# Attention-phase filler work: projections stored in halves through a small strip, a reordered item list, and gates tied to the group number

A Trainium2 kernel in Tile, reviewed for correctness before it was run.

## The reference

~~~python
import math
import jax, jax.numpy as jnp
from jax import lax
import numpy as np
D_MODEL = 1024
BATCH = 1
SEQ = 1024
DEPTH = 1
CHUNK = 64
A_HEADS = 8
A_DK = 128
A_DV = 128
A_CONV = 4
A_W = A_HEADS * A_DV
B_HEADS = 16
B_DH = 64
B_W = B_HEADS * B_DH
B_PREV_CHUNKS = 8
B_MAX_REL = 256
B_REL_SIZE = CHUNK - 1 + B_MAX_REL + 1
D_FF = 2816
FFN_CONV = 3
N_BRANCHES = 2
IN_SPLITS = (3 * A_W, 4 * A_W, 4 * A_W + A_HEADS, 4 * A_W + 2 * A_HEADS,
             4 * A_W + 2 * A_HEADS + B_W, 4 * A_W + 2 * A_HEADS + 2 * B_W,
             4 * A_W + 2 * A_HEADS + 3 * B_W)
IN_COLS = 4 * A_W + 2 * A_HEADS + 3 * B_W + N_BRANCHES * D_MODEL
DEEPNORM_ALPHA = (2.0 * DEPTH) ** 0.25
DEEPNORM_BETA = (8.0 * DEPTH) ** -0.25
LN_EPS = 1e-5
RMS_EPS = 1e-6
L2_EPS = 1e-6
NEG_INF = -1e30
kernel_name = "hybrid_deltanet_bandattn_convffn_deepnorm_adaln"
def layernorm(x, g, b):
    xf = x.astype(jnp.float32)
    mu = jnp.mean(xf, axis=-1, keepdims=True)
    var = jnp.mean(jnp.square(xf - mu), axis=-1, keepdims=True)
    y = (xf - mu) * lax.rsqrt(var + LN_EPS) * g.astype(jnp.float32) + b.astype(jnp.float32)
    return y.astype(x.dtype)
def causal_dwconv(x, w):
    k_width, ch = w.shape
    return lax.conv_general_dilated(
        x, w[:, None, :].astype(x.dtype), window_strides=(1,), padding=[(k_width - 1, 0)],
        dimension_numbers=("NWC", "WIO", "NWC"), feature_group_count=ch)
def l2norm(x):
    return x * lax.rsqrt(jnp.sum(jnp.square(x), axis=-1, keepdims=True) + L2_EPS)
def chunk_gated_delta_rule(q, k, v, g, beta):
    b_, s_, h_, dk = q.shape
    dv = v.shape[-1]
    n_chunks = s_ // CHUNK
    def to_chunks(t):
        return t.reshape(b_, n_chunks, CHUNK, h_, -1).transpose(0, 1, 3, 2, 4)
    q, k, v = to_chunks(q), to_chunks(k), to_chunks(v)
    g = g.reshape(b_, n_chunks, CHUNK, h_).transpose(0, 1, 3, 2)
    beta = beta.reshape(b_, n_chunks, CHUNK, h_).transpose(0, 1, 3, 2)
    g = jnp.cumsum(g, axis=-1)
    causal = jnp.tril(jnp.ones((CHUNK, CHUNK), dtype=bool))
    strict = jnp.tril(jnp.ones((CHUNK, CHUNK), dtype=bool), k=-1)
    diff = g[..., :, None] - g[..., None, :]
    decay = jnp.where(causal, jnp.exp(jnp.where(causal, diff, 0.0)), 0.0)
    k_beta = k * beta[..., None]
    v_beta = v * beta[..., None]
    a_low = jnp.where(strict, jnp.einsum("bnhid,bnhjd->bnhij", k_beta, k) * decay, 0.0)
    eye = jnp.eye(CHUNK, dtype=jnp.float32)
    rhs = jnp.concatenate([v_beta, k_beta * jnp.exp(g)[..., None]], axis=-1)
    sol = lax.linalg.triangular_solve(a_low + eye, rhs, left_side=True, lower=True,
                                      unit_diagonal=True)
    u = sol[..., :dv]
    w = sol[..., dv:]
    qk = jnp.where(causal, jnp.einsum("bnhid,bnhjd->bnhij", q, k) * decay, 0.0)
    def step(state, inp):
        q_n, k_n, u_n, w_n, qk_n, g_n = inp
        v_new = u_n - jnp.einsum("bhck,bhkv->bhcv", w_n, state)
        o_n = (jnp.einsum("bhck,bhkv->bhcv", q_n * jnp.exp(g_n)[..., None], state)
               + jnp.einsum("bhij,bhjv->bhiv", qk_n, v_new))
        g_last = g_n[..., -1]
        k_dec = k_n * jnp.exp(g_last[..., None] - g_n)[..., None]
        state = state * jnp.exp(g_last)[..., None, None] + jnp.einsum("bhck,bhcv->bhkv", k_dec, v_new)
        return state, o_n
    xs = tuple(jnp.moveaxis(t, 1, 0) for t in (q, k, u, w, qk, g))
    state0 = jnp.zeros((b_, h_, dk, dv), jnp.float32)
    _, o = lax.scan(step, state0, xs)
    return o.transpose(1, 0, 3, 2, 4).reshape(b_, s_, h_, dv)
def gated_deltanet(qkv, z, beta_raw, a_raw, conv_w, a_log, dt_bias, norm_w):
    b_, s_, _ = qkv.shape
    qkv = jax.nn.silu(causal_dwconv(qkv, conv_w))
    q, k, v = jnp.split(qkv.astype(jnp.float32), 3, axis=-1)
    q = l2norm(q.reshape(b_, s_, A_HEADS, A_DK)) * (A_DK ** -0.5)
    k = l2norm(k.reshape(b_, s_, A_HEADS, A_DK))
    v = v.reshape(b_, s_, A_HEADS, A_DV)
    beta = jax.nn.sigmoid(beta_raw.astype(jnp.float32))
    g = -jnp.exp(a_log.astype(jnp.float32)) * jax.nn.softplus(
        a_raw.astype(jnp.float32) + dt_bias.astype(jnp.float32))
    o = chunk_gated_delta_rule(q, k, v, g, beta)
    o = o * lax.rsqrt(jnp.mean(jnp.square(o), axis=-1, keepdims=True) + RMS_EPS)
    o = o * norm_w.astype(jnp.float32) * jax.nn.silu(z.astype(jnp.float32).reshape(b_, s_, A_HEADS, A_DV))
    return o.reshape(b_, s_, A_W).astype(qkv.dtype)
def chunk_band_attention(q, k, v, rel_bias):
    b_, s_, h_, dh = q.shape
    n_chunks = s_ // CHUNK
    pad = B_PREV_CHUNKS * CHUNK
    band = (B_PREV_CHUNKS + 1) * CHUNK
    k_pad = jnp.pad(k, ((0, 0), (pad, 0), (0, 0), (0, 0)))
    v_pad = jnp.pad(v, ((0, 0), (pad, 0), (0, 0), (0, 0)))
    qi = np.arange(CHUNK)[:, None]
    kj = np.arange(band)[None, :]
    dist = pad + qi - kj
    idx = np.clip(dist, -(CHUNK - 1), B_MAX_REL) + (CHUNK - 1)
    bias = rel_bias.astype(jnp.float32)[:, idx]
    key_chunk = jnp.arange(band) // CHUNK
    scale = dh ** -0.5
    def one_chunk(n):
        q_n = lax.dynamic_slice_in_dim(q, n * CHUNK, CHUNK, axis=1)
        k_n = lax.dynamic_slice_in_dim(k_pad, n * CHUNK, band, axis=1)
        v_n = lax.dynamic_slice_in_dim(v_pad, n * CHUNK, band, axis=1)
        valid = (n - B_PREV_CHUNKS + key_chunk) >= 0
        s = jnp.einsum("bqhd,bkhd->bhqk", q_n, k_n).astype(jnp.float32) * scale + bias
        s = jnp.where(valid, s, NEG_INF)
        p = jax.nn.softmax(s, axis=-1).astype(v.dtype)
        return jnp.einsum("bhqk,bkhd->bqhd", p, v_n)
    out = lax.map(one_chunk, jnp.arange(n_chunks))
    return out.transpose(1, 0, 2, 3, 4).reshape(b_, s_, h_ * dh)
def setup_inputs(seed: int = 0) -> dict:
    key = jax.random.key(seed)
    ks = jax.random.split(key, 24)
    def nrm(k, shape, scale):
        return jax.random.normal(k, shape, jnp.float32) * scale
    L = DEPTH
    x = nrm(ks[0], (BATCH, SEQ, D_MODEL), 1.0)
    c = nrm(ks[1], (BATCH, D_MODEL), 1.0)
    w_ada = nrm(ks[2], (L, D_MODEL, 6 * D_MODEL), D_MODEL ** -0.5)
    b_ada = nrm(ks[3], (L, 6 * D_MODEL), 0.02)
    w_in = nrm(ks[4], (L, D_MODEL, IN_COLS), D_MODEL ** -0.5)
    b_gate = nrm(ks[5], (L, N_BRANCHES * D_MODEL), 0.1)
    conv_a = nrm(ks[6], (L, A_CONV, 3 * A_W), A_CONV ** -0.5)
    a_log = jnp.log(jax.random.uniform(ks[7], (L, A_HEADS), jnp.float32, minval=1.0, maxval=16.0))
    dt = jnp.exp(jax.random.uniform(ks[8], (L, A_HEADS), jnp.float32,
                                    minval=math.log(1e-3), maxval=math.log(1e-1)))
    dt_bias = dt + jnp.log(-jnp.expm1(-dt))
    norm_a = 1.0 + nrm(ks[9], (L, A_DV), 0.05)
    rel_bias = nrm(ks[10], (L, B_HEADS, B_REL_SIZE), 0.2)
    w_branch_a = nrm(ks[11], (L, A_W, D_MODEL), A_W ** -0.5)
    w_branch_b = nrm(ks[12], (L, B_W, D_MODEL), B_W ** -0.5)
    w_o = nrm(ks[13], (L, D_MODEL, D_MODEL), DEEPNORM_BETA * D_MODEL ** -0.5)
    ln1_g = 1.0 + nrm(ks[14], (L, D_MODEL), 0.05)
    ln1_b = nrm(ks[15], (L, D_MODEL), 0.02)
    w_up = nrm(ks[16], (L, D_MODEL, 2 * D_FF), D_MODEL ** -0.5)
    conv_ffn = nrm(ks[17], (L, FFN_CONV, 2 * D_FF), FFN_CONV ** -0.5)
    b_conv_ffn = nrm(ks[18], (L, 2 * D_FF), 0.02)
    w_down = nrm(ks[19], (L, D_FF, D_MODEL), DEEPNORM_BETA * D_FF ** -0.5)
    ln2_g = 1.0 + nrm(ks[20], (L, D_MODEL), 0.05)
    ln2_b = nrm(ks[21], (L, D_MODEL), 0.02)
    return {"x": x, "c": c, "w_ada": w_ada, "b_ada": b_ada, "w_in": w_in, "b_gate": b_gate,
            "conv_a": conv_a, "a_log": a_log, "dt_bias": dt_bias, "norm_a": norm_a,
            "rel_bias": rel_bias, "w_branch_a": w_branch_a, "w_branch_b": w_branch_b, "w_o": w_o,
            "ln1_g": ln1_g, "ln1_b": ln1_b, "w_up": w_up, "conv_ffn": conv_ffn,
            "b_conv_ffn": b_conv_ffn, "w_down": w_down, "ln2_g": ln2_g, "ln2_b": ln2_b}
def reference(x, c, w_ada, b_ada, w_in, b_gate, conv_a, a_log, dt_bias, norm_a, rel_bias,
              w_branch_a, w_branch_b, w_o, ln1_g, ln1_b, w_up, conv_ffn, b_conv_ffn, w_down,
              ln2_g, ln2_b):
    b_, s_, d_ = x.shape
    c_act = jax.nn.silu(c)
    for l in range(DEPTH):
        mod = (c_act @ w_ada[l] + b_ada[l])[:, None, :]
        shift_t, scale_t, gate_t, shift_f, scale_f, gate_f = jnp.split(mod, 6, axis=-1)
        h = x * (1.0 + scale_t) + shift_t
        proj = h @ w_in[l]
        qkv_a, z_a, beta_raw, a_raw, q_b, k_b, v_b, gates = jnp.split(proj, IN_SPLITS, axis=-1)
        o_a = gated_deltanet(qkv_a, z_a, beta_raw, a_raw, conv_a[l], a_log[l], dt_bias[l], norm_a[l])
        o_b = chunk_band_attention(q_b.reshape(b_, s_, B_HEADS, B_DH),
                                   k_b.reshape(b_, s_, B_HEADS, B_DH),
                                   v_b.reshape(b_, s_, B_HEADS, B_DH), rel_bias[l])
        gate_a, gate_b = jnp.split(jax.nn.sigmoid(gates + b_gate[l]), N_BRANCHES, axis=-1)
        merged = gate_a * (o_a @ w_branch_a[l]) + gate_b * (o_b @ w_branch_b[l])
        mix = merged @ w_o[l]
        x = layernorm(DEEPNORM_ALPHA * x + gate_t * mix, ln1_g[l], ln1_b[l])
        h = x * (1.0 + scale_f) + shift_f
        u = causal_dwconv(h @ w_up[l], conv_ffn[l]) + b_conv_ffn[l]
        u_gate, u_val = jnp.split(u, 2, axis=-1)
        ffn = (jax.nn.silu(u_gate) * u_val) @ w_down[l]
        x = layernorm(DEEPNORM_ALPHA * x + gate_f * ffn, ln2_g[l], ln2_b[l])
    return x
_drawn_inputs = setup_inputs
def setup_inputs(seed=0):
    import zlib
    import numpy as np
    out = dict(_drawn_inputs(seed))
    spreads = {}
    factors = {'b_ada': 3.365,
     'b_gate': 8.0,
     'norm_a': 6.548,
     'rel_bias': 8.0,
     'ln1_b': 2.762,
     'b_conv_ffn': 8.0,
     'ln2_b': 2.756}
    for name, (base, spread) in spreads.items():
        noise = np.random.default_rng([zlib.crc32(name.encode()), seed]).standard_normal(out[name].shape)
        drawn = base * np.exp(spread * noise) if base else spread * noise
        out[name] = __import__('jax').numpy.asarray(drawn.astype(out[name].dtype))
    for name, factor in factors.items():
        out[name] = (out[name] * factor).astype(out[name].dtype)
    return out
~~~

## The kernel before

This version passed the check below.

Parts that the change does not touch are left out, as marked.

~~~python
import math
from contextlib import ExitStack, contextmanager, nullcontext
import concourse.bass as bass
import concourse.tile as tile
from concourse import mybir
from concourse.masks import make_identity
from concourse._compat import with_exitstack
F32 = mybir.dt.float32
F32R = mybir.dt.float32r
AF = mybir.ActivationFunctionType
ALU = mybir.AluOpType
AX = mybir.AxisListType
PSUM = bass.MemoryType.PSUM
DRAM = bass.MemoryType.DRAM
P = 128
S = 1024
D = 1024
NK = 8
NT = 8
HA = 8
HB = 16
ALPHA = 2.0 ** 0.25
LN_EPS = 1e-5
RMS_EPS = 1e-6
L2_EPS = 1e-6
NEG = -1e30
PF = 0
PC = 2000
NB = {}
RB = 3
WB = 3
LAG0 = 2
PTR = 0
G0 = 3
HM = 3
GA = (3, 2, 2, 2, 2, 2, 1)
INV0, INV00, INVS, OUT0, OUTS, TAIL0 = 38,180,14,14,8,10
WA, WB0 = 9, 10
EP = (4,12)
OL = (1,3,5)
PO = ((1, 5, 2, 3, 7, 6, 4), (1, 5, 2, 3, 7, 6, 4))
ED = ((4,0),(5,0),(5,1),(6,0))
MS = 6
LP = (2, 10, 5, 6, 14)
FILL = (120, 124, 123, 121, 110, 128, 150, 110)
SHARE = (0.17, 0.28, 0.33, 0.22)
TS = (0,1,2)
PL = (0,1,2,3)
XM = (0,2,4,6,7)
XP = (0,2)
_T, _E0, _E1 = ([f"{n}{i}" for i in range(m)] for n, m in (("T", 4), ("A", 7), ("B", 7)))
def _at(group, step_, n, first=0):
    return tuple((group, first + step_ * i) for i in range(n))
OB = (*_T, *_E0[0::2], *_E1[0:4], *_at("GO", 1024, 4))
MA = (_E1[5], _E1[6], _E0[1], _E0[3], _E0[5], "GT", "SA", "SB")
AT = {
    "wa": (*_E1[0:6], _T[2], _T[3]), "xj": tuple(_E0[2:7]), "h32": (_E1[6], "SA"), "wab": (_E0[0],),
    "acc0": _at("G", 256, 2, 2048), "acc1": _at("G", 512, 2), "v0": _at("G", 128, 4, 2816), "rab": _at("G", 0, 1, 3328), "abt": _at("G", 0, 1, 1024),
    "bb": _at("G", 0, 1, 3456), "mc": _at("G", 2, 4, 3472), "work": ("FT",),
    "tri": _at("C", 0, 1), "tt0": _at("C", 0, 1, 256),
    "hbg": _at("C", 0, 1, 512), "beta": _at("C", 0, 1, 528), "gc": _at("C", 0, 1, 592),
    "eg": _at("C", 0, 1, 656), "al": _at("C", 0, 1, 720), "dtb": _at("C", 0, 1, 728),
    "one": _at("C", 0, 1, 736),
    "tmp": tuple(_T), "dT": _at("G", 0, 1), "fa": _at("G", 0, 1, 1024), "dd": _at("G", 0, 1, 2048),
    "xt": _at("G", 0, 1, 3072), "zd": _at("G", 0, 1, 3584),
    "ft": _at("F", 256, 2), "pr": _at("F", 256, 2, 512), "gt": _at("GG", 512, 2),
    "vn": _at("V", 128, 3), "sn": _at("V", 128, 3, 384), "jk": _at("V", 0, 1, 768),
    **{n: (_E0[i], _E1[i]) for i, n in enumerate(("y0", "y1", "am", "at", "kd", "vs", "sz"))},
    "smss": _at("SM", 16, 2), "smtail": _at("SM", 4, 2, 32),
    **{"sm" + n: _at("SM", 8, 2, 40 + 16 * i)
       for i, n in enumerate(("egl", "kss", "rk", "bk", "bkk", "nbe", "eq", "so", "ro"))},
    "v": (*_T, _E1[5], _E1[6]), "qh": (_E0[0], _E0[4]), "ql": (_E0[1], _E0[5]), "kh": (_E0[2], "GT"),
    "kl": (_E0[3], "SB"), "ob": (_E0[6],), "ph": (_E1[0], _E1[2]), "pl": (_E1[1], _E1[3]),
    "phx": _at("X", 512, 2), "plx": _at("X", 512, 2, 256),
    "bt": _at("GA", 640, 2), "sb": (*_at("GA", 640, 4, 1280), ("FA", 384), ("SE", 0)),
    "ot": (("GA", 3840), ("FA", 0)), "mx": _at("FA", 4, 8, 256),
    "gb": _at("GB", 512, 2), "macc": _at("M", 0, 1),
    "st": _at("ST", 12, 2), "mv": _at("ST", 4, 4, 36), "gtb": (_E1[0],),
    "r": (_E1[3], ("GL", 0)), "x1": _at("GL", 1024, 2, 1024),
    "h2": _at("GL", 0, 1, 3072),
    "t2": ("T0", "T1", "T2", "T3"), "t3": ("A0", "A2", "A4", "A6"), "t4": ("B5", "B6", "A1", "A3"),
    "t2f": (*_at("TE", 512, 2), *_at("TO", 512, 2)),
    "t3f": (*_at("UE", 512, 2), *_at("UO", 512, 2)),
    "wop": ("W3", "W4", "W5", "W6", "W7", "W8", "FT", "B4", "SA"),
    "wop0": ("W3", "W4", "W5", "W6", "W7", "W8", "SA"), "wr": ("W0", "W1", "W2", "GT"),
    "ws": _at("S", 512, 2), "u": _at("U", 512, 2), "cc": ("B0", "B1", "B2"),
    "yy": ("B3", ("GF", 0), ("GF", 1024)), "c5": _at("GF", 512, 2, 2048), "u2": _at("GF", 512, 2, 3072),
    "dop": ("A0", "A2", "A4", "A6", "T0", "T1", "T2", "T3", "W3", "W4", "W5", "W6", "W7", "W8", "FT", "B4",
            *_at("L", 1024, 8)),
    "dwr": ("W0", "W1", "W2", "B5", "B6"), "dgr": (*_at("GR", 512, 2), *_at("GS", 512, 2)),
    "gfb": ("B2",), "gb2": ("B0", "B1"), "gb1": ("SA", "B3"), "sq": ("A1", "A3"),
    "acc": _at("ACC", 1024, 8), "xr": _at("XR", 1024, 4),
}
RINGS = {"d": (0, 1, 2), "c": (3, 4), "m": (5, 6), "i": (7,), "px": (3,), "pm": (4,),
# ... lines 95 to 98 left out
class Pool:
    def __init__(self, pool, bufs):
        self.pool, self.bufs, self.count = pool, bufs, {}
    def tile(self, shape, dtype, *, tag, name, bufs=None):
        n = bufs or self.bufs
        i = self.count.get(tag, 0)
        self.count[tag] = i + 1
        return self.pool.tile(shape, dtype, tag=f"{tag}_{i % n}", name=name, bufs=1)
@contextmanager
def open_pool(tc, name, bufs=1, **kw):
    with tc.tile_pool(name=name, bufs=1, reuse_waits="tile", **kw) as p:
        yield Pool(p, bufs)
@with_exitstack
def hybrid_layer(
# ... lines 113 to 117 left out
):
    nc = tc.nc
    PE, DVE, ACT, POOL, SP = nc.tensor, nc.vector, nc.scalar, nc.gpsimd, nc.sync
    dbg = dbg or {}
    def pool(name, **kw):
        return open_pool(tc, name, **kw)
    def dump(key, src):
        if key in dbg:
            SP.dma_start(dbg[key], src)
    def f(ap):
        return ap.bitcast(F32)
# ... lines 129 to 138 left out
    def split(h, l, src, he, le):
        if he is ACT or isinstance(he, Chain):
            he.copy(h, src)
        else:
            he.tensor_copy(h, src)
        return le.tensor_tensor(l, src, f(h), ALU.subtract).ins
    def load_split(h, l, src, he, le, a=1):
        raw = W.tile([P, 1024], F32, tag="raw", bufs=RB, name=nm("raw"))
        SP.dma_start(raw.rearrange("p (a b) -> p a b", a=a) if a > 1 else raw, src)
        split(h, l, raw, he, le)
    def kview(w, c0, n):
        return w[:, c0:c0 + n].rearrange("(k p) n -> p k n", p=P)
    x2, out2 = x[0], out[0]
    w_ada2, w_in2 = w_ada[0], w_in[0]
    w_up2, w_down2, w_o2 = w_up[0], w_down[0], w_o[0]
    wbr = (w_branch_a[0], w_branch_b[0])
    cst = ctx.enter_context(pool("cst"))
    scr = ctx.enter_context(pool("scr", space=DRAM))
    oa_d = scr.tile([NK, P, S], F32, tag="oa_d", name="oa_d")
    ob_d = scr.tile([NK, P, S], F32, tag="ob_d", name="ob_d")
    x1_d = scr.tile([NT, P, D], F32, tag="x1_d", name="x1_d")
    rel_d = scr.tile([HB, P, 768], F32, tag="rel_d", name="rel_d")
    mod_d = scr.tile([1, 4 * D], F32, tag="mod_d", name="mod_d")
    gcum_d = scr.tile([HA, S], F32, tag="gcum_d", name="gcum_d")
    qk_d = scr.tile([2 * NK, P, S], F32, tag="qk_d", name="qk_d")
    gates_d = scr.tile([2 * NK, P, S], F32, tag="gates_d", name="gates_d")
    ident = cst.tile([P, P], F32, tag="ident", name="ident")
    make_identity(nc, ident)
    mhalf = cst.tile([P, 2 * NT], F32, tag="mhalf", name="mhalf")
    POOL.memset(mhalf, -0.5)
    ones = cst.tile([P, P], F32, tag="ones", name="ones")
    DVE.memset(ones, 1.0)
    VO = {"c": 0, "b_ada": 8, "b_gate": 56, "b_ffn": 72, "conv_a": 116, "norm": 212,
          "ln1g": 213, "ln1b": 221, "conv_f": 229}
    vt = cst.tile([P, 361], F32, tag="vt", name="vt")
    def col(key, i):
        return vt[:, VO[key] + i:VO[key] + i + 1]
    uid = [0]
    def nm(s):
        uid[0] += 1
        return f"{s}_{uid[0]}"
    W = ctx.enter_context(pool("W"))
    hpool = ctx.enter_context(pool("hT"))
    hh = hpool.tile([P, NK, S], F32R, tag="hh", name="hh")
    hl = hpool.tile([P, NK, S], F32R, tag="hl", name="hl")
    slots = ctx.enter_context(pool("slots"))
    banks = ctx.enter_context(tc.tile_pool(name="ps", bufs=1, reuse_waits="tile", space=PSUM))
    turn, groups = {}, {}
    def group(key, slot, n, dtype=F32):
        if slot in ("hh", "hl"):
            groups[key] = hpool.tile([P, n], dtype, tag=slot, name=nm(slot))
        else:
            groups[key] = place(slot, [P, n], dtype, slot)
    def place(at, shape, dtype, name):
        if isinstance(at, str):
            if at[0] == "W":
                i = int(at[1:])
                return W.pool.tile(shape, dtype, tag=f"{('raw', 'wh', 'wl')[i // 3]}_{i % 3}", name=nm(name), bufs=1)
            return slots.tile(shape, dtype, tag=at, name=nm(name))
        v = groups[at[0]][:, at[1]:at[1] + math.prod(shape[1:])]
        if len(shape) == 3:
            v = v.rearrange("p (a b) -> p a b", a=shape[1])
        elif len(shape) == 4:
            v = v.rearrange("p (a b c) -> p a b c", a=shape[1], b=shape[2])
        return v
    def step(ring, seq):
        i = turn.get(ring, 0)
        turn[ring] = i + 1
        return seq[i % len(seq)]
    def ring(key, shape, dtype=F32):
        return place(step(key, AT[key]), shape, dtype, key)
    def pbank(name, ring_):
        b = step("ps_" + ring_, RINGS[ring_])
        return banks.tile([P, 512], F32, tag=f"b{b}", name=name, bufs=1)
# ... lines 213 to 216 left out
    def wblock(src, a, he=ACT, le=POOL):
        wh = W.tile([P, 1024], F32R, tag="wh", bufs=WB, name=nm("wh"))
        wl = W.tile([P, 1024], F32R, tag="wl", bufs=WB, name=nm("wl"))
        load_split(wh, wl, src, he, le, a)
        return (wh.rearrange("p (a b) -> p a b", a=a), wl.rearrange("p (a b) -> p a b", a=a))
    def mm_fm(ps, w, rh, rl, n, ks=range(NK)):
        wh, wl = w
        for k in ks:
            for a, r in ((wh, rh), (wh, rl), (wl, rh)):
                i = PE.matmul(ps, a[:, k, :], r[k][:, 512 * n:512 * n + 512],
                              start=(k == 0 and a is wh and r is rh),
                              stop=(k == NK - 1 and a is wl))
        return i
# ... lines 230 to 244 left out
    csil = cst.tile([P, NK], F32, tag="csil", name="csil")
# ... lines 246 to 261 left out
    GC = 7 * D + 2 * HA
# ... lines 263 to 308 left out
    LEAD, LAG = 2, LAG0
# ... lines 310 to 323 left out
    for j in range(NK):
# ... lines 325 to 331 left out
        for n in range(2):
            N = slice(512 * n, 512 * n + 512)
# ... lines 334 to 360 left out
    for n in range(2):
        N = slice(512 * n, 512 * n + 512)
# ... lines 363 to 420 left out
    B = [slice(32 * i, 32 * i + 32) for i in range(4)]
# ... lines 422 to 427 left out
    def sm(name, n=NT):
        return ring("sm" + name, [P, n])
    def rsq(v, key, n=NT):
        r_ = sm("r" + key, n)
        POOL.tensor_tensor(r_, v, mhalf[:, 0:n], ALU.pow)
# ... lines 433 to 441 left out
    lane = Lane()
    def project(ps, w, n):
        for k in range(NK):
            for a, r in ((w[0], hhk), (w[0], hlk), (w[1], hhk)):
# ... lines 446 to 456 left out
    class Conv:
        def __init__(self, h, m):
# ... lines 459 to 462 left out
            self.tail = sm("tail", 3)
        def half(self, n):
            N, ti, tail, yf = slice(512 * n, 512 * n + 512), self.ti, self.tail, flat(self.y)
            ps = self.ready[n] if self.ready else dhalf(nm("pqkv"))
# ... lines 467 to 530 left out
    def blocks_out(h, c):
        am, mm = c["am"], c["mm"]
        fa_d = scr.tile([4, NT, 32, 32], F32, tag="fa_d", bufs=2, name=nm("fa_d"))
# ... lines 534 to 543 left out
    def scores(h, c, g):
        G = slice(4 * g, 4 * g + 4)
# ... lines 546 to 686 left out
    def stage_chain(h, c):
# ... lines 688 to 690 left out
        for t in range(NT):
# ... lines 692 to 697 left out
            pv = mtile(nm("pvn"), "c")
            lane.matmul(pv[:, 0:P], am[:, t, :], vs[:, t, :], start=True, stop=True)
            vn = ring("vn", [P, P])
            ACT.copy(vn, pv[:, 0:P])
            yield
            if t < NT - 1:
                pu = mtile(nm("pu"), "c")
                lane.matmul(pu[:, 0:P], kd[:, t, :], vn, start=True, stop=True)
                sn = ring("sn", [P, P])
                if t == 0:
# ... lines 708 to 711 left out
            po = mtile(nm("po"), "c")
            lane.matmul(po[:, 0:P], at[:, t, :], vn, start=True, stop=(t == 0))
            if t:
                lane.matmul(po[:, 0:P], qT[:, t, :], st_, start=False, stop=True)
            ACT.copy(at[:, t, :], po[:, 0:P])
            sumsq(so[:, t:t + 1], po[:, 0:P], po[:, 0:P])
            st_ = sn
            yield
    def stage_out(h, c):
# ... lines 721 to 739 left out
        if h == 0:
            dump("oa0", flat(sz))
    Q0 = 4 * D + 2 * HA
    def qk_block(i):
        def use(n, N, ps):
            gt_ = ring("gt", [P, 512])
            ACT.copy(gt_, ps)
            SP.dma_start(qk_d[i][:, N], gt_)
        return halves("pqk", Q0 + i * P, use)
    def gate_block(j):
        if isinstance(j, tuple):
            return qk_block(j[0])
        def use(n, N, ps):
            gt_ = ring("gt", [P, 512])
            ACT.activation(gt_, ps, AF.Tanh, bias=hbg[:, j:j + 1], scale=0.5)
            SP.dma_start(gates_d[j][:, N], gt_)
        return halves("pgt", GC + j * P, use, pend.pop("g", None))
    def mod_rows(cb):
        C = slice(2 * D + 512 * cb, 2 * D + 512 * cb + 512)
        acc = ring("gt", [P, 512])
        for k0 in range(0, NK, 2):
            rv = W.tile([P, 2, 512], F32, tag="raw", bufs=RB, name=nm("raw"))
# ... lines 762 to 769 left out
        pr_ = mtile(nm("pmod"), "i")
        lane.matmul(pr_, ones, acc, start=True, stop=True)
        row = ring("gt", [P, 512])[0:1, :]
        SP.dma_start(row, b_ada[:, C])
# ... lines 774 to 780 left out
    def wave(stream, offset):
        with tc.high_priority(offset=offset):
            return next(stream, "end") != "end"
    run(gate_block(0))
    run(feed(0, G0, ()))
    lane.pinned = True
    older = None
    for h in range(HA - 1):
        fill, done = feed(h + 1, GA[h], (h, HA - 1)[:1 + (h == HM)]), 0
        total = 4 * 48 + 48 * GA[h] + 32 + 4
        if older is None:
            waves = []
        else:
# ... lines 794 to 801 left out
        for stream, at_ in waves:
            while done < at_:
                done += next(fill, total)
            wave(stream, PC)
        while wave(chain, PC):
            pass
        if older is not None:
            while wave(older, PC):
                pass
        run(fill)
        older = stage_out(h, cs[h])
    oah, oal = hh, hl
    oahk = [oah[:, k, :] for k in range(NK)]
    oalk = [oal[:, k, :] for k in range(NK)]
    hslot = {"qh": Q0, "kh": Q0 + D}
    qk, vts, ma = {}, {}, {}
    def load_w(src):
        return lambda: wblock(kview(*src, P), NK)
    def stored(i):
        return i in EP + LP
    def qk_side(p, key):
        i = (key == "kh") * NK + p
        def load():
            if not stored(i):
                return wblock(kview(w_in2, Q0 + i * P, P), NK)
            raw = W.tile([P, S], F32, tag="raw", bufs=RB, name=nm("raw"))
            SP.dma_start(raw, qk_d[i])
            return raw
        def body(w):
            hi, lo = (ring(key[0] + s_, [P, S], F32R) for s_ in "hl")
            qk.setdefault(p, {}).update({key[0] + "h": hi, key[0] + "l": lo})
            for n in range(2):
                N = slice(512 * n, 512 * n + 512)
                if stored(i):
                    ps = w[:, N]
                else:
                    ps = pbank(nm("pqk"), "qkv")
                    yield from project(ps, w, n)
                if key == "qh":
                    ACT.activation(hi[:, N], ps, AF.Copy, scale=0.125)
                    DVE.scalar_tensor_tensor(lo[:, N], ps, 0.125, f(hi[:, N]), ALU.mult, ALU.subtract)
                else:
                    ACT.copy(hi[:, N], ps)
                    DVE.tensor_tensor(lo[:, N], ps, f(hi[:, N]), ALU.subtract)
        return load, body
    def qk_late(i):
        def body(w):
            raw = W.tile([P, S], F32, tag="raw", bufs=RB, name=nm("raw"))
            for n in range(2):
                N = slice(512 * n, 512 * n + 512)
                ps = pbank(nm("pqk"), "qkv")
                yield from project(ps, w, n)
                ACT.copy(raw[:, N], ps)
                SP.dma_start(qk_d[i][:, N], raw[:, N])
        return lambda: wblock(kview(w_in2, Q0 + i * P, P), NK), body
    def v_proj(g):
        def load():
            return [wblock(w_in2[4 * P * i:4 * P * i + 4 * P,
                                 Q0 + 2 * D + 256 * g:Q0 + 2 * D + 256 * g + 256].rearrange(
                                     "(k p) n -> p k n", p=P), 4) for i in range(2)]
        def body(w):
            for t in range(NT):
                ps = pbank(nm("pv"), "qkv")
                for k in range(NK):
                    wh, wl = w[k // 4]
                    for r, a in ((hh, wh), (hh, wl), (hl, wh)):
                        lane.matmul(ps[:, 0:256], r[:, k, t * P:t * P + P], a[:, k % 4, :],
                                    start=(k == 0 and r is hh and a is wh),
                                    stop=(k == NK - 1 and r is hl))
                        yield 0.52
                if t == 0:
                    for q in range(2):
                        vts[2 * g + q] = [ring("v", [P, 4, 2, P], F32R) for _ in range(2)]
                for q in range(2):
                    dst = vts[2 * g + q][t // 4][:, t % 4]
                    src = ps[:, P * q:P * q + P].rearrange("p (e d) -> p e d", e=2)
                    ACT.copy(dst[:, :, 0:64], src)
                    DVE.tensor_tensor(dst[:, :, 64:P], src, f(dst[:, :, 0:64]), ALU.subtract)
        return load, body
    def branch_a_in():
        def body(_):
            for k in range(NK):
                load_split(oahk[k], oalk[k], oa_d[k], ACT, POOL if k in OL else DVE)
            yield 0
        return lambda: None, body
    def branch_a(j):
        def body(w):
            ma[j] = place(MA[j], [P, S], F32, "ma")
            for n in range(2):
                N = slice(512 * n, 512 * n + 512)
                ps = pbank(nm("pbr"), "a")
                yield from project(ps, w, n)
                gt_ = ma[j][:, N]
                SP.dma_start(gt_, gates_d[j][:, N])
                DVE.scalar_tensor_tensor(gt_, gt_, 1.0, ps, ALU.add, ALU.mult)
            for k in {5: (0, 1), 6: (2, 3, 4), 7: (5, 6, 7)}.get(j, ()):
                load_split(obh[k], obl[k], ob_d[k], ACT, DVE)
        return lambda: wblock(kview(wbr[0], j * P, P), NK), body
    def fills(items):
        nxt = items[0][0]()
        for i, (_, body) in enumerate(items):
            w, nxt = nxt, items[i + 1][0]() if i + 1 < len(items) else None
            yield from body(w)
    class Pair:
        def __init__(self, p):
            self.p = p
            self.bt = []
            for e in range(2):
                bt = ring("bt", [P, 640])
                src = rel_d[2 * p + e].rearrange("r s -> (r s)")[127:127 + 767 * P].rearrange("(p s) -> p s", p=P)
                for c in (slice(384, 640), slice(0, 384)):
                    SP.dma_start(bt[:, c], src[:, c])
                POOL.memset(bt[0:64, 576:640], NEG)
                POOL.memset(bt[64:128, 0:64], NEG)
                self.bt.append(bt)
            self.ob = None
    spare = list(range(len(AT["sb"])))
    class Group:
        def __init__(self, pair, t0):
            self.pair, self.ts = pair, (t0, t0 + 1)
            self.sb, self.slot = {}, {}
            blocks = [(j, t) for j in range(max(0, t0 - 4), t0 + 2) for t in self.ts if t - 4 <= j <= t]
            self.js = sorted(set(j for j, _ in blocks), key=lambda j: -sum(1 for b in blocks if b[0] == j))
            blocks.sort(key=lambda b: (-self.js.index(b[0]), b[1]))
            self.blocks, self.pieces = blocks, [None, None]
        def spans(self):
# ... lines 928 to 932 left out
        def scores(self):
            return [lambda a=a: self.score(*a) for a in self.spans()]
        def score(self, t, n, nb, i):
            x = qk[self.pair.p]
            cw, c0, j0 = n // nb, 640 - n, max(0, t - 4)
            if i == 0:
                for e in range(2):
                    self.slot[e, t] = spare.pop(0)
                    self.sb[e, t] = (place(AT["sb"][self.slot[e, t]], [P, 640], F32, "sb"), ring("mx", [P, 4]))
            ps = [pbank(nm("ps"), "s") for _ in range(2)]
            for a, b in (("qh", "kh"), ("ql", "kh"), ("qh", "kl")):
                for e in range(2):
                    E = slice(64 * e, 64 * e + 64)
                    lane.matmul(ps[e][:, 0:cw], x[a][E, t * P:t * P + P],
                                x[b][E, j0 * P + i * cw:j0 * P + (i + 1) * cw],
                                start=(a == "qh" and b == "kh"), stop=(b == "kl"))
            for e in range(2):
                sb, mx = self.sb[e, t]
                DVE.tensor_tensor_reduce(
                    sb[:, i * cw:(i + 1) * cw], ps[e][:, 0:cw],
                    self.pair.bt[e][:, c0 + i * cw:c0 + (i + 1) * cw], -1.0,
                    3.0e38 if i == 0 else mx[:, 0:1], ALU.add, ALU.min, mx[:, i:i + 1])
            if i == nb - 1:
                for e in range(2):
                    sb, mx = self.sb[e, t]
                    ACT.activation(sb[:, 0:n], sb[:, 0:n], AF.Exp, bias=mx[:, nb - 1:nb], scale=-1.0,
                                   accum_out=mx[:, 2:3])
                    DVE.reciprocal(mx[:, 3:4], mx[:, 2:3])
                    POOL.tensor_scalar(sb[:, 0:n], sb[:, 0:n], mx[:, 3:4], 0.0, ALU.mult, ALU.add)
        def turns(self, e):
            return [lambda b0=b0: self.turn(e, b0) for b0 in range(0, len(self.blocks), 4)]
        def turn(self, e, b0):
            bl = self.blocks[b0:b0 + 4]
            if b0 == 0:
                self.pieces[e] = [[ring("ph", [P, 8, P], F32R), ring("pl", [P, 8, P], F32R)]]
                if len(self.blocks) > 8:
                    self.pieces[e].append([ring("phx", [P, 2, P], F32R), ring("plx", [P, 2, P], F32R)])
            pp = pbank(nm("pp"), "pt").rearrange("p (b q) -> p b q", b=4)[:, 0:len(bl), :]
            for i, (j, t) in enumerate(bl):
                o = (j - max(0, t - 4)) * P
                lane.transpose(pp[:, i, :], self.sb[e, t][0][:, o:o + P], ident)
            ph, pl = self.pieces[e][b0 // 8]
            B = slice(b0 % 8, b0 % 8 + len(bl))
            ACT.copy(ph[:, B, :], pp)
            DVE.tensor_tensor(pl[:, B, :], pp, f(ph[:, B, :]), ALU.subtract)
            if b0 + 4 >= len(self.blocks):
                spare.extend(self.slot[e, t] for t in self.ts)
        def output(self, e):
            pair, js, t0 = self.pair, self.js, self.ts[0]
            if pair.ob is None:
                pair.ob = ring("ob", [P, S])
            po = pbank(nm("po"), "po")
            for ji, j in enumerate(js):
                idx = [i for i, b in enumerate(self.blocks) if b[0] == j]
                q0 = (self.blocks[idx[0]][1] - t0) * P
                n = len(idx) * P
                o = idx[0] % 8
                pm = [v[:, o:o + len(idx), :].rearrange("p b q -> p (b q)") for v in self.pieces[e][idx[0] // 8]]
                w = vts[pair.p][j // 4][:, j % 4, e, :]
                for pi in ((0, 1), (1, 0))[ji == len(js) - 1]:
                    m = 64 if pi else P
                    lane.matmul(po[0:m, q0:q0 + n], w[:, 0:m], pm[pi], start=(ji == 0 and pi == 0),
                                stop=(ji == len(js) - 1 and pi == 0))
            a0, b0 = 64 * e, 64 - 64 * e
            tmp = ring("ot", [P, 256])
            N = slice(P * t0, P * t0 + 256)
            ACT.copy(tmp[a0:a0 + 64, :], po[b0:b0 + 64, 0:256])
            DVE.tensor_tensor(pair.ob[a0:a0 + 64, N], po[a0:a0 + 64, 0:256], tmp[a0:a0 + 64, :], ALU.add)
            if e == 1 and t0 % 4 == 2:
                H = slice(P * t0 - 256, P * t0 + 256)
                SP.dma_start(ob_d[pair.p][:, H], pair.ob[:, H])
                if "ob" in dbg:
                    SP.dma_start(dbg["ob"][pair.p * P:pair.p * P + P, H], pair.ob[:, H])
    items = []
    for p in (0, 1):
        items += [qk_side(p, "qh"), qk_side(p, "kh")] + ([v_proj(0)] if p == 0 else [])
    items += [qk_late(i) for i in LP[0:3]]
    items += [qk_side(2, "qh"), qk_side(2, "kh"), v_proj(1), qk_side(3, "qh"), qk_side(3, "kh"), qk_late(LP[3]),
              qk_side(4, "qh"), qk_side(4, "kh"), v_proj(2), qk_side(5, "qh"), qk_side(5, "kh"), qk_late(LP[4]),
              qk_side(6, "qh"), qk_side(6, "kh"), v_proj(3), qk_side(7, "qh"), qk_side(7, "kh"), branch_a_in()]
    items += [branch_a(j) for j in range(NK)]
    fill, done = fills(items), 0
    def fill_to(x):
        nonlocal done
        while done < x:
            done += next(fill, 1e9)
    h, total = HA - 1, 4 * 48 + 100
    waves = [(older, OUT0 + OUTS * i) for i in range(3)]
    inv, chain, last = stage_inverse(h, cs[h]), stage_chain(h, cs[h]), stage_out(h, cs[h])
    waves += [(inv, INV0 + INVS * i) for i in range(4)]
    c0 = INV0 + 4 * INVS
    waves += [(chain, c0 + (total - TAIL0 - c0) * p / pos[-1]) for p in pos]
    for stream, at_ in waves:
        fill_to(at_)
        wave(stream, PC)
    group("GA", "G", 4096)
    group("FA", "FT", 1024)
    for stream in (older, chain):
        while wave(stream, PC):
            pass
    fill_to(total)
    group("X", _E1[4], 1024, F32R)
    group("SE", "SA", 1024)
    pairs = [Pair(0)]
    now = Group(pairs[0], 0)
    wave(last, PC)
    for s_ in now.scores():
        s_()
        wave(last, PC)
    while wave(last, PC):
        pass
    done, owed = 0, None
    for g in range(4 * NK):
        p, q = divmod(g, 4)
        seq, then = [], None
        T = [now.turns(e) for e in range(2)]
        if g + 1 < 4 * NK:
            p1, q1 = divmod(g + 1, 4)
            if q1 == 0:
                pairs.append(Pair(p1))
            then = Group(pairs[p1], 2 * q1)
        sc = then.scores() if then else []
        mid = [T[1][0], lambda: now.output(0), *T[1][1:]]
        half = len(sc) // 2
        def weave(a, b):
            return [x for i in range(max(len(a), len(b))) for x in (*a[i:i + 1], *b[i:i + 1])]
        seq = [T[0][0], *([owed] if owed else []), *weave(sc[:half], T[0][1:]), *weave(sc[half:], mid)]
        start_, part = sum(FILL[:p]) + FILL[p] * sum(SHARE[:q]), FILL[p] * SHARE[q]
        for i, w in enumerate(seq):
            w()
            fill_to(start_ + part * (i + 1) / len(seq))
        owed = lambda now=now: now.output(1)
        now = then
    owed()
    lane.pinned = False
    group("GO", "G", 4096, F32R)
    group("M", _E1[4], 1024)
    group("GB", "FT", 1024)
    group("ST", "ST", 52)
    obh, obl = ([place(o, [P, S], F32R, "ob") for o in OB[i::2]] for i in range(2))
    for _ in fill:
        pass
    wo = []
    mh, ml = (t_.rearrange("p k s -> p (k s)").rearrange("p (t k q) -> p t k q", t=NT, k=NK)
              for t_ in (hh, hl))
    for j in range(NK):
        w = wblock(kview(wbr[1], j * P, P), NK)
        for n in range(2):
            N = slice(512 * n, 512 * n + 512)
            ps = pbank(nm("pbr"), "b")
            mm_fm(ps, w, obh, obl, n)
            gt_ = ring("gb", [P, 512])
            SP.dma_start(gt_, gates_d[NK + j][:, N])
            DVE.scalar_tensor_tensor(gt_, gt_, 1.0, ps, ALU.add, ALU.mult)
            POOL.tensor_tensor(gt_, gt_, ma[j][:, N], ALU.add)
            T4 = slice(4 * n, 4 * n + 4)
            split(mh[:, T4, j, :], ml[:, T4, j, :], gt_.rearrange("p (t q) -> p t q", t=4), ACT, DVE)
            if "merged" in dbg:
                SP.dma_start(dbg["merged"][j * P:j * P + P, N], gt_)
        if j % 2 == 1 or j == NK - 1:
            for k in ([j // 2] if j < NK - 1 else range(3, NK)):
# ... lines 1094 to 1096 left out
                wo.append((a, b))
    def bcast(key, src):
        t_ = ring(key, [P, D])
        SP.dma_start(t_, src.partition_broadcast(P).rearrange("p o n -> p (o n)"))
        return t_
    mark = {}
    def stats(halves):
        st_ = ring("st", [P, 2, 6])
        for i, v in enumerate(halves):
            DVE.bn_stats(st_[:, i, :], v)
        mv = ring("mv", [P, 4])
# ... lines 1108 to 1120 left out
    def mix(t):
        ps = [pbank(nm("pwo"), "wo") for _ in range(2)]
        for n_, k in [(n, k) for n in ((0,), (1,)) for k in range(NK)] if t >= MS else [((0, 1), k) for k in range(NK)]:
            for a, b in ((mh, 0), (mh, 1), (ml, 0)):
                for n in n_:
                    PE.matmul(ps[n], a[:, t, k, :], wo[k][b][:, 512 * n:512 * n + 512],
                              start=(k == 0 and a is mh and b == 0),
                              stop=(k == NK - 1 and a is ml))
        return ps
    ps, nxt = mix(0), mix(1)
    mrow = ring("macc", [P, P])[0:16, :]
    SP.dma_start(mrow, mod_d[:, D:3 * D].rearrange("o (r p) -> (o r) p", p=P))
    pmr = pbank("pmr", "t")
    PE.transpose(pmr[:, 0:16], mrow, ident[0:16, 0:16])
    aff = cst.tile([P, 24], F32, tag="aff", name="aff")
# ... lines 1136 to 1140 left out
    DVE.tensor_tensor(b1f, pmr[:, 0:8], b1f, ALU.add)
    for key, slot in (("TE", "FT"), ("TO", "B4"), ("UE", "B1"), ("UO", "B2")):
        group(key, slot, 1024)
    def features(h32, r, g, act=ACT):
        pn = pbank(nm("pn"), "t")
# ... lines 1146 to 1150 left out
    def first(t, t1, b12, dve):
        for i, part in enumerate((mh, ml)):
            dve.tensor_tensor(t1, t1 if i else b12, f(part[:, t - 4, 0:4]), ALU.subtract)
    def second(b22, t1, dve):
        return dve.tensor_tensor(ring("t2f", [P, 4, P]), b22, t1, ALU.subtract).ins
    def third(h32, dve):
        dve.tensor_tensor(ring("t3f", [P, 4, P]), h32[:, 4:8], h32[:, 0:4], ALU.subtract)
    for t in range(NT):
        if 0 < t < NT - 1:
            nxt = mix(t + 1)
        r = ring("r", [P, D])
        SP.dma_start(r, x2[t * P:t * P + P, :])
        m_ = ring("x1", [P, D])
        for n in range(2):
            N = slice(512 * n, 512 * n + 512)
# ... lines 1166 to 1168 left out
        if t < MS:
            DVE.scalar_tensor_tensor(r, r, ALPHA, m_, ALU.mult, ALU.add)
        norm(r, r, [slice(0, 512), slice(512, 1024)] if t >= MS else [slice(0, 1024)])
        SP.dma_start(x1_d[t], r)
        if t == NT - 1:
# ... lines 1174 to 1181 left out
        if t < NT - 2:
            split(mh[:, t], ml[:, t], h32, ACT if t >= 4 else DVE, DVE)
        ps = nxt
    OPS = {1: ("A11", "B11"), 2: ("A12", "B21"), 3: ("S4", "B22"), 4: ("A22", "T4"),
           5: ("S1", "T1"), 6: ("S2", "T2"), 7: ("S3", "T3")}
    ADD, SUB = ALU.add, ALU.subtract
    NP = 22
    g_d = scr.tile([NP, P, S], F32, tag="g_d", name="g_d")
# ... lines 1190 to 1193 left out
    for n in ("T2", "T3", "T4"):
        tu[n] = [[ring(n.lower(), [P, 2, 512], F32R) for _ in range(2)] for _ in range(2)]
        hb[n] = [[tu[n][v][k // 2][:, k % 2, :] for k in range(4)] for v in range(2)]
    def part(v, T, k0, t0, a):
        return f((mh, ml)[v][:, T + t0:T + t0 + 2, k0 + 2 * a:k0 + 2 * a + 2, :]).rearrange(
            "p t k q -> p k t q")
    def build(n, dve):
        res = []
        for t0, a in ((0, 0), (0, 1), (2, 0), (2, 1)):
            key = {"T3": ("UE", "UO")}.get(n, ("TE", "TO"))[t0 // 2]
            src = groups[key].rearrange("p (t k q) -> p t k q", t=2, k=4)[
                :, :, 2 * a:2 * a + 2].rearrange("p t k q -> p k t q")
            h, l = (tu[n][v][a].rearrange("p k (t q) -> p k t q", q=P)[:, :, t0:t0 + 2] for v in range(2))
            res.append((h, l, src, t0, a))
        if n == "T4":
            for v, op in ((0, SUB), (1, ADD)):
                for _, _, src, t0, a in res:
                    b21 = part(v, 0, 4, t0, a)
                    dve.tensor_tensor(src, *((src, b21) if v else (b21, src)), op)
        return [x[:3] for x in res]
# ... lines 1214 to 1216 left out
    class Up:
# ... lines 1218 to 1282 left out
        def total(self):
            if hasattr(self, "u") and hasattr(self, "y"):
                self.t = ring("u2", [P, 512])
                DVE.tensor_tensor(self.t, self.y, self.u, ADD)
                for fn in self.done.values():
                    fn()
        def later(self, key, fn):
            if hasattr(self, "t"):
                fn()
# ... lines 1292 to 1385 left out
    class Row:
        def __init__(self, p, h):
# ... lines 1388 to 1393 left out
            split(*self.w, raw_w, ACT, DVE)
        def add(self, i, ps, ns, first=False, last=False):
            for u, v in ((0, 0), (0, 1), (1, 0)):
                for n in ns:
# ... lines 1398 to 1400 left out
    HEAD, TAIL = ((2, 2), (4, 1)), (4, 8)
# ... lines 1402 to 1485 left out
_INS = ['x', 'c', 'w_ada', 'b_ada', 'w_in', 'b_gate', 'conv_a', 'a_log', 'dt_bias', 'norm_a',
        'rel_bias', 'w_branch_a', 'w_branch_b', 'w_o', 'ln1_g', 'ln1_b', 'w_up', 'conv_ffn',
        'b_conv_ffn', 'w_down', 'ln2_g', 'ln2_b']
_OUTS = [((1, 1024, 1024), 'float32')]
def kernel(**inputs):
# ... lines 1491 to 1498 left out
    for name in _INS:
        a = _np.ascontiguousarray(inputs[name])
        arrays[f"in_{name}_dram"] = a
        args.append(nc.dram_tensor(f"in_{name}_dram", a.shape, _mybir.dt.from_np(a.dtype), kind="ExternalInput").ap())
    for i, (shape, dtype) in enumerate(_OUTS):
        dt = _mybir.dt.from_np(_np.dtype(dtype))
        args.append(nc.dram_tensor(f"out_{i}_dram", shape, dt, kind="ExternalOutput").ap())
# ... lines 1506 to 1511 left out
~~~

## The change

The attention phase hides projection matmuls between the score, transpose and output work of 32 groups. This version adds projection 7 to those computed early and parked in DRAM. It splits each parked projection into two independent halves and stages them through a 256-column strip of spare space instead of a full `raw` tile. Every filler item now says whether it costs matmul time and after which group it may be emitted. Short items can then be prefetched together, and `FILL` can be levelled across the pairs without an item overtaking the buffers it reuses.

~~~diff
--- before.py
+++ after.py
@@ -40,10 +40,10 @@
 OL = (1,3,5)
 PO = ((1, 5, 2, 3, 7, 6, 4), (1, 5, 2, 3, 7, 6, 4))
 ED = ((4,0),(5,0),(5,1),(6,0))
 MS = 6
-LP = (2, 10, 5, 6, 14)
-FILL = (120, 124, 123, 121, 110, 128, 150, 110)
+LP = (2, 10, 5, 6, 14, 7)
+FILL = (120, 124, 123, 121, 123, 121, 107, 110)
 SHARE = (0.17, 0.28, 0.33, 0.22)
 TS = (0,1,2)
 PL = (0,1,2,3)
 XM = (0,2,4,6,7)
@@ -71,9 +71,9 @@
        for i, n in enumerate(("egl", "kss", "rk", "bk", "bkk", "nbe", "eq", "so", "ro"))},
     "v": (*_T, _E1[5], _E1[6]), "qh": (_E0[0], _E0[4]), "ql": (_E0[1], _E0[5]), "kh": (_E0[2], "GT"),
     "kl": (_E0[3], "SB"), "ob": (_E0[6],), "ph": (_E1[0], _E1[2]), "pl": (_E1[1], _E1[3]),
     "phx": _at("X", 512, 2), "plx": _at("X", 512, 2, 256),
-    "bt": _at("GA", 640, 2), "sb": (*_at("GA", 640, 4, 1280), ("FA", 384), ("SE", 0)),
+    "bt": _at("GA", 640, 2), "sb": (*_at("GA", 640, 4, 1280), ("FA", 384), ("SE", 0)), "lq": (("SE", 640),),
     "ot": (("GA", 3840), ("FA", 0)), "mx": _at("FA", 4, 8, 256),
     "gb": _at("GB", 512, 2), "macc": _at("M", 0, 1),
     "st": _at("ST", 12, 2), "mv": _at("ST", 4, 4, 36), "gtb": (_E1[0],),
     "r": (_E1[3], ("GL", 0)), "x1": _at("GL", 1024, 2, 1024),
@@ -843,18 +843,22 @@
                 else:
                     ACT.copy(hi[:, N], ps)
                     DVE.tensor_tensor(lo[:, N], ps, f(hi[:, N]), ALU.subtract)
         return load, body
-    def qk_late(i):
-        def body(w):
-            raw = W.tile([P, S], F32, tag="raw", bufs=RB, name=nm("raw"))
-            for n in range(2):
-                N = slice(512 * n, 512 * n + 512)
+    def late(i):
+        own = {}
+        def load():
+            own["w"] = wblock(kview(w_in2, Q0 + i * P, P), NK)
+        def half(n):
+            def body(_):
                 ps = pbank(nm("pqk"), "qkv")
-                yield from project(ps, w, n)
-                ACT.copy(raw[:, N], ps)
-                SP.dma_start(qk_d[i][:, N], raw[:, N])
-        return lambda: wblock(kview(w_in2, Q0 + i * P, P), NK), body
+                yield from project(ps, own["w"], n)
+                for c in (0, 256):
+                    part = ring("lq", [P, 256])
+                    ACT.copy(part, ps[:, c:c + 256])
+                    SP.dma_start(qk_d[i][:, 512 * n + c:512 * n + c + 256], part)
+            return body
+        return [(load, half(0), True, -1), (lambda: None, half(1), True, -1)]
     def v_proj(g):
         def load():
             return [wblock(w_in2[4 * P * i:4 * P * i + 4 * P,
                                  Q0 + 2 * D + 256 * g:Q0 + 2 * D + 256 * g + 256].rearrange(
@@ -896,13 +900,26 @@
                 DVE.scalar_tensor_tensor(gt_, gt_, 1.0, ps, ALU.add, ALU.mult)
             for k in {5: (0, 1), 6: (2, 3, 4), 7: (5, 6, 7)}.get(j, ()):
                 load_split(obh[k], obl[k], ob_d[k], ACT, DVE)
         return lambda: wblock(kview(wbr[0], j * P, P), NK), body
+    group_no = [-1]
     def fills(items):
-        nxt = items[0][0]()
-        for i, (_, body) in enumerate(items):
-            w, nxt = nxt, items[i + 1][0]() if i + 1 < len(items) else None
-            yield from body(w)
+        ws = {}
+        def load(i):
+            while i < len(items) and i not in ws:
+                ws[i] = items[i][0]()
+                if items[i][2]:
+                    return
+                i += 1
+            while i in ws and not items[i][2]:
+                i += 1
+        load(0)
+        for i, (_, body, units, after) in enumerate(items):
+            if units:
+                load(i + 1)
+            while group_no[0] < after:
+                yield None
+            yield from body(ws.pop(i))
     class Pair:
         def __init__(self, p):
             self.p = p
             self.bt = []
@@ -1002,21 +1019,27 @@
                 H = slice(P * t0 - 256, P * t0 + 256)
                 SP.dma_start(ob_d[pair.p][:, H], pair.ob[:, H])
                 if "ob" in dbg:
                     SP.dma_start(dbg["ob"][pair.p * P:pair.p * P + P, H], pair.ob[:, H])
-    items = []
-    for p in (0, 1):
-        items += [qk_side(p, "qh"), qk_side(p, "kh")] + ([v_proj(0)] if p == 0 else [])
-    items += [qk_late(i) for i in LP[0:3]]
-    items += [qk_side(2, "qh"), qk_side(2, "kh"), v_proj(1), qk_side(3, "qh"), qk_side(3, "kh"), qk_late(LP[3]),
-              qk_side(4, "qh"), qk_side(4, "kh"), v_proj(2), qk_side(5, "qh"), qk_side(5, "kh"), qk_late(LP[4]),
-              qk_side(6, "qh"), qk_side(6, "kh"), v_proj(3), qk_side(7, "qh"), qk_side(7, "kh"), branch_a_in()]
-    items += [branch_a(j) for j in range(NK)]
+    def side(p, key):
+        return (*qk_side(p, key), not stored((key == "kh") * NK + p), 4 * p - 5 if p > 1 else -1)
+    def both(p):
+        return [side(p, "qh"), side(p, "kh")]
+    def vals(g):
+        return [(*v_proj(g), True, 8 * g - 4 if g else -1)]
+    l5, l7 = late(5), late(7)
+    items = [*both(0), *vals(0), *both(1), *late(2), *late(10), l5[0], *both(2), l5[1], *vals(1), *both(3), *both(4),
+             *late(6), *vals(2), side(5, "kh"), side(5, "qh"), *late(14), l7[0], *both(6), l7[1], *vals(3),
+             side(7, "kh"), side(7, "qh"), (*branch_a_in(), False, -1)]
+    items += [(*branch_a(j), True, a) for j, a in enumerate((25, 25, 27, 27, 31, 31, 32, 31))]
     fill, done = fills(items), 0
     def fill_to(x):
         nonlocal done
         while done < x:
-            done += next(fill, 1e9)
+            u = next(fill, 1e9)
+            if u is None:
+                return
+            done += u
     h, total = HA - 1, 4 * 48 + 100
     waves = [(older, OUT0 + OUTS * i) for i in range(3)]
     inv, chain, last = stage_inverse(h, cs[h]), stage_chain(h, cs[h]), stage_out(h, cs[h])
     waves += [(inv, INV0 + INVS * i) for i in range(4)]
@@ -1056,15 +1079,19 @@
         half = len(sc) // 2
         def weave(a, b):
             return [x for i in range(max(len(a), len(b))) for x in (*a[i:i + 1], *b[i:i + 1])]
         seq = [T[0][0], *([owed] if owed else []), *weave(sc[:half], T[0][1:]), *weave(sc[half:], mid)]
+        group_no[0] = g - 1
         start_, part = sum(FILL[:p]) + FILL[p] * sum(SHARE[:q]), FILL[p] * SHARE[q]
         for i, w in enumerate(seq):
             w()
+            if i == (owed is not None):
+                group_no[0] = g
             fill_to(start_ + part * (i + 1) / len(seq))
         owed = lambda now=now: now.output(1)
         now = then
     owed()
+    group_no[0] = 4 * NK
     lane.pinned = False
     group("GO", "G", 4096, F32R)
     group("M", _E1[4], 1024)
     group("GB", "FT", 1024)
~~~

## The check

The check is the build for the chip, then a run in the instruction-level simulator with its race detector on. The run must end, and the outputs must be finite and agree with the reference within bounds. The ways it can end:

A. it passes
B. a data race: two accesses to the same memory (SBUF, PSUM or DRAM) that nothing orders, a PSUM bank conflict among them
C. a semaphore race: a wait that different increments can meet, or an increment or clear that is not ordered with a wait and can change what the wait sees
D. deadlock or hang: instructions wait on each other for ever, whether the build finds the cycle, the simulator stops, or the run times out
E. NaN or inf turns up in an output or on the way
F. wrong values: finite, but they differ from the reference by more than the check allows
G. a read of memory that was never written or still holds another tile's data, or an access out of bounds
H. the build refuses the kernel: no space, an operand or instruction that the hardware rules do not allow, or a check of the builder such as low-precision accumulation
I. the chip stops the program with an error

## The review, before the run

Project yields are taken as one unit per matmul, so 24 per half; this matches the 48 per block in `total`.

**The strip `lq`.** `("SE",640)` with [P,256] covers columns 640:896 of a 1024-column group. The score buffer `("SE",0)` covers 0:640, so they do not overlap. Reuse is ACT copy, SP DMA, next ACT copy inside one tracked tile, so the next copy waits for the DMA. This can stall but does not race.

`group("SE", ...)` is opened only after `fill_to(total)`. The items before `late(2)` cost 96 + 99.84 + 96 = 291.84 against 292, so one matmul of `late(2)` is emitted early. The strip is first touched after 24 matmuls, when the group exists. `ma[6]` takes slot SA behind gate 32, set after the last `owed()`.

**Parked projections, write before read.** Loads run one costed item ahead.
- qk_d[2] and qk_d[10] are read when `l5[0]` starts, after both late items.
- qk_d[5] is read when `side(5,"kh")` starts, after `l5[1]`.
- qk_d[6] and qk_d[14] are read when `l7[0]` starts.
- qk_d[7] is read when `side(7,"kh")` starts, after `l7[1]`.
- qk_d[4] and qk_d[12] come from `EP` as before.

**`load` in `fills`.** Each call starts just past a costed item and stops at the next costed one, so `ws.pop(i)` always finds its key. The trailing `while` has no effect. `late` returns None as its load value, but the test is key membership.

**Weight slots, three deep.** Number the blocks L2=0, L10=1, L5=2, V1=3,4, S3=5,6, L6=7, V2=8,9, S5k=10, L14=11, L7=12, V3=13,14, S7k=15. V1 loads when `l5[1]` starts and replaces L2 and L10, both finished, while L5 stays. V3 replaces S5k and L14 while L7 stays. `raw` also closes: raw(2) is consumed before V1b takes its slot, raw(6) before V3b.

**Gates against slot reuse.**
- `side(p)` reuses the q/k slots of pair p−2. That pair's last scores, for group 4p−5, are emitted at g=4p−6; the gate is 4p−5.
- `vals(1)` to `vals(3)` replace pairs 0, 2 and 4 at the latest. Their last `owed` outputs come at g=4, 12 and 20. The gates are 4, 12 and 20, and `group_no` rises only after `owed` has run.
- ma[0] and ma[1] (B5, B6) need pair 5 finished at g=24; gate 25. A1 and A3 need the scores of group 27, emitted at g=26; gate 27. A5, GT and SB need g=30; gate 31.

**Arrival in time.** Cumulative `FILL` is 120, 244, 367, 488, 611, 732, 839, 949; emitted work is `done`+1.
- `vals(1)` ends at 243.84, needed at g=8, where the target was 244.
- `side(3)` ends at 339.84, needed by the scores at g=11, where the preceding target was 339.94. The resume that meets the closed gate of `side(4)` first emits the closing copies.
- `vals(2)` ends at 487.68 against 488. `side(5)` ends at 535.68 against 583.94.
- `side(6)` sits at 607.68, inside g=19, needed at g=23.
- `vals(3)` ends at 731.52 against 732. `side(7)` ends at 779.52 against 815.46.

The loop stops inside `branch_a(3)`, so `obh` is not used before it is assigned. The final drain has `group_no` = 32 and cannot spin on None.

**hh/hl overwrite.** `branch_a_in` follows every projection in the list, and the tiles are tracked.

**PSUM.** Each half takes its own bank and is gated before `pbank`, so no bank is held across a closed gate. Evacuation by ACT, then DMA from SBUF, matches the Trainium skill's PSUM page, which says DMA cannot reach PSUM.

**Numerics.** Projection 7 makes an fp32 round trip; the accumulation order within each projection is unchanged.

Least trust: the hand-set gates and margins of `FILL`, where a missed arrival would be a build-time KeyError or a read of an unfilled tile. Every one closes.

A 88%, B 2%, C 1%, D 4%, E 0.5%, F 1%, G 2%, H 1%, I 0.5%

Forecast: A.

## The result

The version passed the check. It also gave the right result on a Trainium2 chip.

## An earlier try

An earlier version of this change produced NaN or inf:

~~~text
NonfiniteError: qk_d_66 has 131072 nan elements, 100%
~~~

From that version to this one:

~~~diff
--- before.py
+++ after.py
@@ -838,28 +838,32 @@
                     ps = pbank(nm("pqk"), "qkv")
                     yield from project(ps, w, n)
                 if key == "qh":
                     ACT.activation(hi[:, N], ps, AF.Copy, scale=0.125)
                     DVE.scalar_tensor_tensor(lo[:, N], ps, 0.125, f(hi[:, N]), ALU.mult, ALU.subtract)
                 else:
                     ACT.copy(hi[:, N], ps)
                     DVE.tensor_tensor(lo[:, N], ps, f(hi[:, N]), ALU.subtract)
         return load, body
-    def qk_late(i):
-        def body(w):
-            for n in range(2):
+    def late(i):
+        own = {}
+        def load():
+            own["w"] = wblock(kview(w_in2, Q0 + i * P, P), NK)
+        def half(n):
+            def body(_):
                 ps = pbank(nm("pqk"), "qkv")
-                yield from project(ps, w, n)
+                yield from project(ps, own["w"], n)
                 for c in (0, 256):
                     part = ring("lq", [P, 256])
                     ACT.copy(part, ps[:, c:c + 256])
                     SP.dma_start(qk_d[i][:, 512 * n + c:512 * n + c + 256], part)
-        return lambda: wblock(kview(w_in2, Q0 + i * P, P), NK), body
+            return body
+        return [(load, half(0), True, -1), (lambda: None, half(1), True, -1)]
     def v_proj(g):
         def load():
             return [wblock(w_in2[4 * P * i:4 * P * i + 4 * P,
                                  Q0 + 2 * D + 256 * g:Q0 + 2 * D + 256 * g + 256].rearrange(
                                      "(k p) n -> p k n", p=P), 4) for i in range(2)]
         def body(w):
             for t in range(NT):
                 ps = pbank(nm("pv"), "qkv")
                 for k in range(NK):
@@ -1014,24 +1018,23 @@
             if e == 1 and t0 % 4 == 2:
                 H = slice(P * t0 - 256, P * t0 + 256)
                 SP.dma_start(ob_d[pair.p][:, H], pair.ob[:, H])
                 if "ob" in dbg:
                     SP.dma_start(dbg["ob"][pair.p * P:pair.p * P + P, H], pair.ob[:, H])
     def side(p, key):
         return (*qk_side(p, key), not stored((key == "kh") * NK + p), 4 * p - 5 if p > 1 else -1)
     def both(p):
         return [side(p, "qh"), side(p, "kh")]
-    def late(i):
-        return [(*qk_late(i), True, -1)]
     def vals(g):
         return [(*v_proj(g), True, 8 * g - 4 if g else -1)]
-    items = [*both(0), *vals(0), *both(1), *late(2), *late(10), *both(2), *late(5), *vals(1), *both(3), *both(4),
-             *late(6), *vals(2), side(5, "kh"), side(5, "qh"), *late(14), *both(6), *late(7), *vals(3),
+    l5, l7 = late(5), late(7)
+    items = [*both(0), *vals(0), *both(1), *late(2), *late(10), l5[0], *both(2), l5[1], *vals(1), *both(3), *both(4),
+             *late(6), *vals(2), side(5, "kh"), side(5, "qh"), *late(14), l7[0], *both(6), l7[1], *vals(3),
              side(7, "kh"), side(7, "qh"), (*branch_a_in(), False, -1)]
     items += [(*branch_a(j), True, a) for j, a in enumerate((25, 25, 27, 27, 31, 31, 32, 31))]
     fill, done = fills(items), 0
     def fill_to(x):
         nonlocal done
         while done < x:
             u = next(fill, 1e9)
             if u is None:
                 return
~~~

## Which parts matter

Each of these was run through the same check:

- the change without its part at lines 44 to 45 (from `LP = (2, 10, 5, 6, 14)`) of the kernel before: passed the check

## Why

**Prefetch against the parked rows.** This is the riskiest place, and the earlier try decides it. `load` runs one costed item ahead and takes every uncosted item on the way. A stored `side` item is uncosted, and its load is the DRAM read `SP.dma_start(raw, qk_d[i])`.

In the earlier try the list was `*late(2), *late(10), *both(2), *late(5)`, with each `late` one item. When `late(10)` began, `load(i + 1)` walked through both sides of pair 2. `qk_d[2]` was complete, but `qk_d[10]` was read before any write to it had been traced. Dependencies follow trace order, so nothing made the read wait for the later write.

`*late(14), *both(6)` repeated the pattern for `qk_d[14]`. The message fits: 131072 is 128 × 1024, one whole row block, 100% NaN. It does not name the row; by code order `qk_d[10]` comes first.

**What the passing version does.** It places half of another costed projection in front: `*late(10), l5[0], *both(2), l5[1]` and `*late(14), l7[0], *both(6), l7[1]`.
- When the second half of `late(10)` starts, `load` stops at `l5[0]`.
- Pair 2 is loaded when `l5[0]` starts. By then `late(2)` and `late(10)` have each traced their four `SP.dma_start(qk_d[i]...)` writes, so each read follows its write.
- `qk_d[5]` is read when `side(5,"kh")` starts and `qk_d[7]` when `side(7,"kh")` starts, long after their second halves.

Splitting without the inserted half would still read the second half of `qk_d[10]` too early (not run).

**The split itself.** `own["w"]` is filled by the load of half 0. Half 1 loads `None` but has its key in `ws`. At the load of `vals(1)`, which takes two of the three `wh`/`wl` slots, `late(2)` and `late(10)` are finished and only projection 5 is live.

**The strip.** `("SE", 640)` covers columns 640 to 895, while the score buffer `("SE", 0)` ends at 640. One matmul of `late(2)` is emitted before `group("SE", "SA", 1024)`, but the first copy into the strip comes only after a full half. Each copy waits for the previous DMA through the tracked tile. The earlier try had the same strip.

**Gates.** `while group_no[0] < after: yield None` stands before `body`, so the gated item takes no `ring` slot or PSUM bank while its gate is closed; the weight or `raw` tiles of the items after it are taken before the gate. `vals(1)` reuses T0 and T1, the slots of pair 0. Its gate of 4 opens at g=4 only after `owed`, the last output of pair 0, has been traced. A gate one too low could re-place a slot before its last reader is traced (not run).

**`LP` and `FILL`.** With the old pair of lines the check also passed. There `stored(7)` is false, so `side(7,"qh")` computes its own projection and the parked row is unused.

With the old `FILL`, `vals(3)` still owes a few matmuls of its last `t` when group 24 begins. Group 24 uses only `j` of 0 and 1, so the `V` deadlines are looser than whole-projection counts suggest.

**Not settled.** No run shows the new `FILL` with the old `LP`, or the reverse. None lowers a gate or moves the strip. Counts through `project` take one unit per matmul; part of that code is left out.

## On a chip

The version also gave the right result on a Trainium2 chip, so little stays open here for values. A place that rests on DMA ordering is the DRAM round trip through `qk_d`: the Trainium skill's DMA page says that two DMAs on one queue are not ordered, so the load must wait on the store's completion semaphore. The kernel leaves that wait to the framework, which can insert it only because the write is traced first.

## The review in hindsight

The forecast was right. The deciding step was "qk_d[2] and qk_d[10] are read when `l5[0]` starts, after both late items", with its twin for `qk_d[6]` and `qk_d[14]`. That is the point at which the earlier try failed, and the review closed it by following `load` item by item.

The ranking had a real flaw. The review gave least trust to "the hand-set gates and margins of `FILL`". The run with the old `LP` and `FILL` passed, though it left the gates as they are, while splitting the parked items and reordering the list separated NaN from a pass. The review did not say that `l5[0]` between `late(10)` and `both(2)` is what holds the read back. Asking what happens with that half removed would have shown it: `load` would run straight into `qk_d[10]`.

The deadline "`vals(3)` ends at 731.52 against 732" was also stricter than the code needs, because the first group of a pair reads only the first two `V` blocks.

## What to carry to other kernels

When loads are prefetched across a list of work items, find for each load the item during which it is issued, not the one that uses it, and check that every write it reads has been traced by then. Look hardest where the producer stands directly before its consumer: a lookahead of one item then reads the buffer before it is written. Automatic dependency tracking does not mend this, because a read traced before the write is not made to wait for it. A NaN count equal to one whole block can come from a read ahead of all its writes.
